# A change to a kernel

A Trainium2 kernel in Tile. Each change is traced through the code before it is run; then its result is given, and at the end why.

## The inputs

From the reference program:

~~~python
D_MODEL = 1024
BATCH = 1
SEQ = 1024
DEPTH = 1
ATTN_WIDTH = D_MODEL // 2
ATTN_HEAD_DIM = 64
ATTN_QK_DIM = ATTN_HEAD_DIM // 2
ATTN_HEADS = ATTN_WIDTH // ATTN_HEAD_DIM
POOL_WIDTH = D_MODEL // 4
POOL_WINDOWS = (2, 4, 8, 16)
POOL_GROUPS = len(POOL_WINDOWS)
POOL_GROUP_DIM = POOL_WIDTH // POOL_GROUPS
CONV_WIDTH = D_MODEL // 4
CONV_GROUPS = 4
CONV_K = 3
MIX_WIDTH = ATTN_WIDTH + POOL_WIDTH + CONV_WIDTH
IN_WIDTH = 3 * ATTN_WIDTH + POOL_WIDTH + 3 * CONV_WIDTH
D_FF = ((8 * D_MODEL // 3 + 255) // 256) * 256
Q_BLOCK = 128
EPS = 1e-6
kernel_name = "hymba_style_diffattn_pool_shortconv_encoder"
_drawn_inputs = setup_inputs
def setup_inputs(seed: int = 0) -> dict:
    key = jax.random.key(seed)
    ks = jax.random.split(key, 20)
    f32 = jnp.float32
    n = lambda k, shape, s: jax.random.normal(k, shape, f32) * s
    return {
        "x": n(ks[0], (BATCH, SEQ, D_MODEL), 1.0),
        "c": n(ks[1], (BATCH, D_MODEL), 1.0),
        "w_ada": n(ks[2], (DEPTH, D_MODEL, 6 * D_MODEL), D_MODEL ** -0.5),
        "b_ada": n(ks[3], (DEPTH, 6 * D_MODEL), 0.02),
        "g_mix": 1.0 + n(ks[4], (DEPTH, D_MODEL), 0.1),
        "w_in": n(ks[5], (DEPTH, D_MODEL, IN_WIDTH), D_MODEL ** -0.5),
        "lambda_q1": n(ks[6], (DEPTH, ATTN_QK_DIM), 0.1),
        "lambda_k1": n(ks[7], (DEPTH, ATTN_QK_DIM), 0.1),
        "lambda_q2": n(ks[8], (DEPTH, ATTN_QK_DIM), 0.1),
        "lambda_k2": n(ks[9], (DEPTH, ATTN_QK_DIM), 0.1),
        "g_subln": 1.0 + n(ks[10], (DEPTH, ATTN_WIDTH), 0.1),
        "w_pool": n(ks[11], (DEPTH, POOL_GROUPS, POOL_GROUP_DIM, POOL_GROUP_DIM), POOL_GROUP_DIM ** -0.5),
        "pool_scale": 1.0 + n(ks[12], (DEPTH, POOL_WIDTH), 0.1),
        "conv_w": n(ks[13], (DEPTH, CONV_K, CONV_WIDTH), 0.5),
        "w_out": n(ks[14], (DEPTH, MIX_WIDTH, D_MODEL), MIX_WIDTH ** -0.5),
        "g_ffn": 1.0 + n(ks[15], (DEPTH, D_MODEL), 0.1),
        "w_gate_up": n(ks[16], (DEPTH, D_MODEL, 2 * D_FF), D_MODEL ** -0.5),
        "w_down": n(ks[17], (DEPTH, D_FF, D_MODEL), D_FF ** -0.5),
        "g_final": 1.0 + n(ks[18], (D_MODEL,), 0.1),
    }
def setup_inputs(seed=0):
    import zlib
    import numpy as np
    out = dict(_drawn_inputs(seed))
    spreads = {}
    factors = {'lambda_q1': 8.0, 'lambda_k1': 8.0, 'lambda_q2': 6.15, 'lambda_k2': 8.0}
    for name, (base, spread) in spreads.items():
        noise = np.random.default_rng([zlib.crc32(name.encode()), seed]).standard_normal(out[name].shape)
        drawn = base * np.exp(spread * noise) if base else spread * noise
        out[name] = __import__('jax').numpy.asarray(drawn.astype(out[name].dtype))
    for name, factor in factors.items():
        out[name] = (out[name] * factor).astype(out[name].dtype)
    return out
~~~

## The kernel

This version passes the check below. Parts that the changes do not touch are left out, as marked.

~~~python
from collections import deque
from contextlib import ExitStack
import concourse.bass as bass
import concourse.tile as tile
from concourse import mybir
from concourse._compat import with_exitstack
F32 = mybir.dt.float32
F32R = mybir.dt.float32r
I32 = mybir.dt.int32
BF16 = mybir.dt.bfloat16
AF = mybir.ActivationFunctionType
ALU = mybir.AluOpType
AX = mybir.AxisListType
PSUM = bass.MemoryType.PSUM
DRAM = bass.MemoryType.DRAM
P = 128
S = 1024
D = 1024
NK = D // P
NH = 8
DQ = 32
DV = 64
DFF = 2816
NF = DFF // P
EPS = 1e-6
LAMBDA_INIT = 0.8 - 0.6
QSCALE = DQ ** -0.5
# ... lines 28 to 34 stand in the diff
    ctx: ExitStack,
    tc: tile.TileContext,
    x, w_ada1, w_ada2, b_ada, w_in, w_pool, w_out, w_gate_up, w_down, g_final,
    vecs, lams4, k_tab, k_diag, k_kb, k_qb,
    out,
):
    nc = tc.nc
    x = x[0]
    out = out[0]
    w_out, w_down, w_pool = w_out[0], w_down[0], w_pool[0]
    f = lambda ap: ap.bitcast(F32)
    const = ctx.enter_context(tc.tile_pool(name="const", bufs=1))
    dram = ctx.enter_context(tc.tile_pool(name="dram", bufs=1, space=DRAM))
    wst = ctx.enter_context(tc.tile_pool(name="wst", bufs=2))
    small = ctx.enter_context(tc.tile_pool(name="small", bufs=4))
    qk_dram = {(a, j): dram.tile([2, P, S], F32R, name=f"{a}_dram{j}") for a in "qk" for j in range(4)}
    x1_dram = dram.tile([8, P, D], F32, name="x1_dram")
    gt_dram = dram.tile([2, D], F32, name="gt_dram")
    t_dram = dram.tile([3, P, 4, S // 2], F32, name="t_dram")
    a_dram = dram.tile([7, NF // 2, P, S // 2], F32, name="a_dram")
    y_dram = dram.tile([NK, P, S], F32, name="y_dram")
# ... lines 56 to 74 left out
    amul = const.tile([P, 2, NK], F32, name="amul")
    gs8 = early.tile([P, 4], F32, name="gs8")
    neglam = early.tile([P, 1], F32, name="neglam")
    psM = ctx.enter_context(tc.tile_pool(name="psM", bufs=2, space=PSUM))
# ... lines 79 to 81 left out
    hpool = hst.enter_context(tc.tile_pool(name="hpool", bufs=1, side="right"))
    hh = [hpool.tile([P, S], F32R, tag=f"hh{k}", name=f"hh{k}") for k in range(NK)]
    hl = [hpool.tile([P, S], F32R, tag=f"hl{k}", name=f"hl{k}") for k in range(NK)]
    def inv_sqrt(dst, v, eng):
# ... lines 86 to 90 left out
        for _ in range(3):
# ... lines 92 to 100 left out
    def inv_rms(dst, s, b):
# ... lines 102 to 105 left out
        ts(v, s, RS / D, b, op0=ALU.mult, op1=ALU.add)
# ... lines 107 to 112 left out
    def gemv_rows(pt, wt, j0, nj):
        for j in range(j0, j0 + nj):
            q = 32 * (j % 4)
            nc.tensor.matmul(pt[q:q + 32, :], cz[:, j, :], wt[:, j - j0, :],
# ... lines 117 to 127 left out
    def prep(src, hi_eng, lo_eng, pool=wst, bufs=2):
        raw = pool.tile([P, NK, P], F32, tag="raw", name="raw", bufs=bufs)
        nc.sync.dma_start(raw, src)
        hi = pool.tile([P, NK, P], F32R, tag="hi", name="whi", bufs=bufs)
        lo = pool.tile([P, NK, P], F32R, tag="lo", name="wlo", bufs=bufs)
        for a, b in ((0, 4), (4, 8)):
            if hi_eng is nc.scalar:
                nc.scalar.copy(hi[:, a:b], raw[:, a:b])
            else:
                hi_eng.tensor_copy(hi[:, a:b], raw[:, a:b])
            lo_eng.tensor_tensor(lo[:, a:b], raw[:, a:b], f(hi[:, a:b]), op=ALU.subtract)
        return hi, lo
    pq = psS.tile([P, S], F32, tag="S", name="pq")
    pk = psS.tile([P, S], F32, tag="S", name="pk")
    with ExitStack() as st:
        sx = st.enter_context(tc.tile_pool(name="sx", bufs=1))
        sw = st.enter_context(tc.tile_pool(name="sw", bufs=2))
        xt, wad = [], {}
        def load_x(u):
            for t in range(4 * u, 4 * u + 4, 2):
                a = sw.tile([P, 2, D], F32, tag="wada", name="x2", bufs=9)
                for i in range(2):
                    nc.sync.dma_start(a[:, i], x[(t + i) * P:(t + i + 1) * P, :])
                    xt.append(a[:, i])
# ... lines 152 to 157 left out
        w0 = [prep(w_in[0], nc.scalar, nc.vector)]
        load_ada(0)
        w0.append(prep(w_in[4], nc.scalar, nc.vector))
# ... lines 161 to 163 left out
        nc.sync.dma_start(lamv.rearrange("p a b -> p (a b)"), lams4.to_broadcast([P, 4 * DQ]))
# ... lines 165 to 168 left out
        xT = sx.tile([P, NK, S], F32, name="xT")
        sqd = sx.tile([P, S], F32, name="sqd")
        def x_root(t0, n):
            sl = slice(t0, t0 + n)
            for t in range(t0, t0 + n):
                nc.scalar.activation(sqd, xt[t], AF.Square, accum_out=ss[:, t:t + 1])
            nc.vector.tensor_scalar(rs[:, sl], ss[:, sl], 1.0 / D, EPS, op0=ALU.mult, op1=ALU.add)
            inv_sqrt(rs2[:, sl], rs[:, sl], nc.vector)
        def x_tile(t):
            nc.vector.tensor_scalar(xt[t], xt[t], rs2[:, t:t + 1], None, op0=ALU.mult)
            for g, (pool, tag) in enumerate(((psM, "mm"), (psT, "pt"))):
# ... lines 180 to 184 left out
                if g == 0:
                    nc.scalar.copy(dst, src)
# ... lines 187 to 189 left out
        def gemv(q):
            pgs[q] = pt = psT.tile([P, 512], F32, tag="pt", name="pg")
            for i, n in enumerate((q, 4 + q)):
# ... lines 193 to 196 left out
        def mod_fin(q):
            rows = sw.tile([P, 512], F32, tag="rows", name="rows", bufs=1)
            nc.scalar.copy(rows, pgs[q])
            cols = row_cols(psT.tile([P, 512], F32, tag="pt", name="pc"), rows)
            for i, n in enumerate((q, 4 + q)):
                sl = slice(2 * n, 2 * n + 2)
# ... lines 203 to 205 left out
        def first_mm(q, u):
            hs = slice(u * 512, u * 512 + 512)
            for k in (2 * q, 2 * q + 1):
                xk = xT[:, k, hs]
                nc.vector.tensor_scalar(xk, xk, amul[:, 0, k:k + 1], modc[:, k:k + 1], op0=ALU.mult, op1=ALU.add)
                nc.scalar.copy(hh[k][:, hs], xk)
                nc.vector.tensor_tensor(hl[k][:, hs], xk, f(hh[k][:, hs]), op=ALU.subtract)
            for (hi, lo), ps in zip(w0, (pq[:, hs], pk[:, hs])):
                for k in (2 * q, 2 * q + 1):
                    for i, (wt, b) in enumerate(((hi, hh), (lo, hh), (hi, hl))):
                        nc.tensor.matmul(ps, wt[:, k, :], b[k][:, hs],
                                         start=(k == 0 and i == 0), stop=(k == NK - 1 and i == 2))
# ... lines 218 to 248 left out
    sp_ = sst.enter_context(tc.tile_pool(name="sp", bufs=1, side="right"))
    def proj_steps(w, done):
        hi, lo = w
        pp = []
        for half in range(2):
            pp.append(psM.tile([P, 512], F32, tag="mm", name=f"pp{half}"))
            hs = slice(half * 512, half * 512 + 512)
# ... lines 256 to 263 left out
    def spill(pair, which, parts, scale):
        th = sp_.tile([P, S], F32R, tag="pU", name="qkh", bufs=1)
        tl = sp_.tile([P, S], F32R, tag="pA", name="qkl", bufs=1)
        for u in range(2):
            hs = slice(u * 512, u * 512 + 512)
# ... lines 269 to 285 left out
    def vdone(pair):
        def fn(pp):
            vT = sp_.tile([P, S], F32, tag="pB", name="vT", bufs=1)
            for u in range(2):
                nc.scalar.copy(vT[:, u * 512:(u + 1) * 512], pp[u])
            def late():
                vn = ap.tile([P, NK, P], F32, tag="vn", name="vn", bufs=2)
                for u in range(2):
                    pt = psM.tile([P, 512], F32, tag="mm", name="ptv")
                    for t in range(4):
                        tt = 4 * u + t
                        nc.tensor.transpose(pt[:, t * P:(t + 1) * P], vT[:, tt * P:(tt + 1) * P], ident)
                    nc.scalar.copy(vn[:, 4 * u:4 * u + 4, :].rearrange("p a b -> p (a b)"), pt)
                vnat[pair] = vn
            return late
        return fn
    def ystore(idx, ap_, lo=0, n=S):
        nc.sync.dma_start(y_dram[idx, :, lo:lo + n], ap_)
    def pooldone(ci):
        def fn(pp):
            W = 1040
            U = sp_.tile([P, W], F32, tag="pU", name="pU", bufs=1)
            A = sp_.tile([P, W], F32, tag="pA", name="pA", bufs=1)
            B = sp_.tile([P, W], F32, tag="pB", name="pB", bufs=1)
            nc.gpsimd.memset(U[:, 0:8], 0.0)
            nc.gpsimd.memset(U[:, 1032:1040], 0.0)
            for u in range(2):
                nc.scalar.copy(U[:, 8 + u * 512:8 + (u + 1) * 512], pp[u])
            g = nc.gpsimd
            g.tensor_tensor(A[:, 1:1039], U[:, 0:1038], U[:, 1:1039], op=ALU.add)
            if ci == 0:
                g.tensor_tensor(B[64:P, 2:1038], A[64:P, 1:1037], A[64:P, 3:1039], op=ALU.add)
            else:
                g.tensor_tensor(B[:, 2:1038], A[:, 1:1037], A[:, 3:1039], op=ALU.add)
                g.tensor_tensor(A[:, 4:1036], B[:, 2:1034], B[:, 6:1038], op=ALU.add)
                g.tensor_tensor(B[64:P, 8:1032], A[64:P, 4:1028], A[64:P, 12:1036], op=ALU.add)
            for pr, T in ((slice(0, 64), A), (slice(64, P), B)):
                for e0, c0 in ((8, 1), (1024, 9)):
                    g.tensor_tensor(T[pr, e0:e0 + 8], T[pr, e0:e0 + 8], cnt[pr, ci, c0:c0 + 8], op=ALU.mult)
                    g.tensor_tensor(U[pr, e0:e0 + 8], T[pr, e0:e0 + 8], U[pr, e0:e0 + 8], op=ALU.subtract)
                nc.vector.scalar_tensor_tensor(U[pr, 16:1024], T[pr, 16:1024], cnt[pr, ci, 0:1], U[pr, 16:1024],
                                       op0=ALU.mult, op1=ALU.subtract)
            wp = sp_.tile([P, P], F32, tag="wp", name="wp", bufs=1)
            nc.gpsimd.memset(wp, 0.0)
            nc.sync.dma_start(wp[0:64, 0:64], w_pool[2 * ci])
            nc.sync.dma_start(wp[64:P, 64:P], w_pool[2 * ci + 1])
            def late():
                for u in range(2):
                    pt = psM.tile([P, 512], F32, tag="mm", name="ptp")
                    nc.tensor.matmul(pt, wp, U[:, 8 + u * 512:8 + (u + 1) * 512], start=True, stop=True)
                    ys = ap.tile([P, 512], F32, tag="ysf", name="ys", bufs=1)
                    nc.scalar.activation(ys, pt, AF.Copy, scale=vcol[:, 68 + ci:69 + ci])
                    ystore(4 + ci, ys, u * 512, 512)
            late.at = 13
            return late
        return fn
    cv = {}
    def conv_c(ci):
        def fn(pp):
            cs = sp_.tile([P, S], F32, tag="pA", name="cs", bufs=1)
            for u in range(2):
                nc.scalar.copy(cs[:, u * 512:(u + 1) * 512], pp[u])
            cv["c"] = cs
        return fn
    def conv_x(ci):
        def fn(pp):
            U = sp_.tile([P, 1026], F32, tag="pU", name="cU", bufs=1)
            nc.gpsimd.memset(U[:, 0:1], 0.0)
            nc.gpsimd.memset(U[:, 1025:1026], 0.0)
            for u in range(2):
                nc.vector.tensor_tensor(U[:, 1 + u * 512:1 + (u + 1) * 512], pp[u],
                                        cv["c"][:, u * 512:(u + 1) * 512], op=ALU.mult)
            t = sp_.tile([P, S], F32, tag="pB", name="ct", bufs=1)
            w = lambda i: vcol[:, 70 + 2 * i + ci:71 + 2 * i + ci]
            nc.scalar.activation(t, U[:, 0:1024], AF.Copy, scale=w(0))
            nc.vector.scalar_tensor_tensor(t, U[:, 1:1025], w(1), t, op0=ALU.mult, op1=ALU.add)
            nc.vector.scalar_tensor_tensor(t, U[:, 2:1026], w(2), t, op0=ALU.mult, op1=ALU.add)
            cv["t"] = t
        return fn
    def conv_b(ci):
        def fn(pp):
            for u in range(2):
                ys = ap.tile([P, 512], F32, tag="ysf", name="ysc", bufs=1)
                nc.vector.tensor_tensor(ys, pp[u], cv["t"][:, u * 512:(u + 1) * 512], op=ALU.mult)
                ystore(6 + ci, ys, u * 512, 512)
        return fn
    ada_rows = {}
    def ada_steps(n, u, wt):
        pt = psM.tile([P, 512], F32, tag="mm", name="pga")
        for j in range(4):
            q = 32 * j
            nc.tensor.matmul(pt[q:q + 32, :], cz[:, 4 * u + j, :], wt[:, j, :],
                             start=True, stop=True, tile_position=(0, q))
        yield GEMV_US
        if u == 0:
            ada_rows[n] = sp_.tile([P, 512], F32, tag="rows", name="rows2", bufs=1)
            nc.scalar.copy(ada_rows[n], pt)
# ... lines 383 to 385 left out
        def late():
            if 6 <= n < 10:
                mod_cols(rows, n, psM, "mm")
            else:
                pb = psM.tile([P, 512], F32, tag="mm", name="pb")
                nc.tensor.matmul(pb[0:1, :], ones, rows, start=True, stop=True)
                r1 = ap.tile([P, 512], F32, tag="ysf", name="row1", bufs=1)
                nc.scalar.copy(r1[0:1, :], pb[0:1, :])
                nc.sync.dma_start(gt_dram[n // 6:n // 6 + 1, (n % 2) * 512:(n % 2) * 512 + 512], r1[0:1, :])
        return late
    def ada_load(n, u):
        wt = sp_.tile([P, 4, 512], F32, tag="wad", name="wada2", bufs=1)
        nc.sync.dma_start(wt, w_ada2[n - 4, u])
        return wt
    yn, ctxs = {}, {}
    def qk(u, p):
# ... lines 402 to 405 left out
        slot = qb % 4
        Q, K = stacks[("q", h)], stacks[("k", h)]
        qs = slice(qb * P, (qb + 1) * P)
        sp = psS.tile([P, S], F32, tag="S", name="sp")
        for half in range(2):
            nc.tensor.matmul(sp[:, half * 512:(half + 1) * 512], Q[:96 + NB, p, qs],
                             K[:96 + NB, p, half * 512:(half + 1) * 512],
                             start=True, stop=(half != qb // 4))
# ... lines 414 to 418 left out
        ctxs[u // 4].setdefault(slot, []).append(e)
    def combine_e(u):
        cx = ctxs[u // 4]
        slot = u % 4
# ... lines 423 to 428 left out
    def transpose_e(u, g):
        cx = ctxs[u // 4]
        slot = u % 4
        E = cx[slot]
        if slot % 2 == 0 and g == 0:
            cx["dt"].append(ap.tile([P, NK, 256], F32, tag="dt", name="dt", bufs=2))
# ... lines 435 to 439 left out
        nc.scalar.copy(dt[:, 4 * g:4 * g + 4, (slot % 2) * P:(slot % 2 + 1) * P],
                       pt.rearrange("p (a b) -> p a b", b=P))
    def tail_av(w):
# ... lines 443 to 447 left out
        for kc in range(NK):
            for sub in range(2):
                nc.tensor.matmul(po[sub * 64:sub * 64 + 64, :256], vn[:, kc, c0:c0 + DV],
                                 cx["dt"][sub][:, kc, :], start=(kc == 0), stop=(kc == NK - 1),
                                 tile_position=(0, sub * 64))
        oT = ap.tile([P, 256], F32, tag="oT", name="oT", bufs=2)
        nc.scalar.copy(oT, po[:, :256])
        cx["oT"] = oT
    def tail_norm(w):
# ... lines 457 to 463 left out
        nc.scalar.copy(o4.rearrange("p (s j) d -> p s j d", s=2),
# ... lines 465 to 479 left out
        nc.vector.tensor_tensor(yn[key][:, :, c0:c0 + DV], o4,
                                rr.unsqueeze(2).to_broadcast([P, 4, DV]), op=ALU.mult)
# ... lines 482 to 487 left out
        py = psT.tile([P, 512], F32, tag="pt", name="py")
# ... lines 489 to 491 left out
        nc.scalar.activation(ys, py, AF.Copy, scale=gs8[:, pair:pair + 1])
        ystore(pair, ys, win * 512, 512)
        y_ready.add((pair, win))
    def job(fc, done):
        def load():
            with tc.high_priority(PRIO_LOAD):
                return prep(w_in[fc], nc.scalar, nc.vector)
        def fin(pp):
            with tc.high_priority(PRIO_DONE):
                return done(pp)
        return load, (lambda w: proj_steps(w, fin))
    def ada_job(n, u):
        return (lambda: ada_load(n, u)), (lambda w: ada_steps(n, u, w))
    def gate_bc(r, gt):
        n = 2 + 3 * r
        m = wst.tile([P, D], F32, tag="lo", name="m_bc")
        nc.sync.dma_start(gt, b_ada[0:1, n * D:(n + 1) * D].to_broadcast([P, D]))
# ... lines 509 to 553 stand in the diff
        y_load(0)
        yield 0.0
    yops, y_ready = {}, set()
    def y_load(t):
        if t in yops or t > 7 or (2, t // 4) not in y_ready:
            return
        pool, ts_ = po_["A"], slice(t * P, (t + 1) * P)
        yr = pool.tile([P, 7, P], F32, tag="yr", name="yr")
        nc.sync.dma_start(yr[:, 0:4], y_dram[4:8, :, ts_].rearrange("k p n -> p k n"))
        nc.sync.dma_start(yr[:, 4:7], y_dram[0:3, :, ts_].rearrange("k p n -> p k n"))
        yh = pool.tile([P, 7, P], F32R, tag="yh", name="yh", bufs=2)
        yl = pool.tile([P, 7, P], F32R, tag="yl", name="yl", bufs=2)
        nc.scalar.copy(yh, yr)
        nc.vector.tensor_tensor(yl, yr, f(yh), op=ALU.subtract)
        yops[t] = yh, yl
    def out_early(t):
        def gen(_):
            y_load(t)
            while t not in yops:
                yield None
                y_load(t)
            yh, yl = yops[t]
            for u in range(2):
                us = slice(u * 512, (u + 1) * 512)
                xt = po_["x"].pop() if po_["x"] else po_["A"].tile([P, 512], F32, tag="xt", name="xt", bufs=3)
                nc.sync.dma_start(xt, x[t * P:(t + 1) * P, us])
                po = psM.tile([P, 512], F32, tag="mm", name="po")
                for j, k in enumerate(K_EARLY):
                    for i, (a, b) in enumerate(((yh, woh), (yl, woh), (yh, wol))):
                        nc.tensor.matmul(po, a[:, j, :], b[k][:, us], start=(j == 0 and i == 0),
                                         stop=(j == 6 and i == 2))
                    if j in (1, 3, 5):
                        if u == 0 and j == 3:
                            y_load(t + 1)
                        yield 6 * MM_US
                nc.vector.tensor_tensor(xt, xt, po, op=ALU.add)
# ... lines 590 to 596 stand in the diff
        pool, cs = po_["A"], slice(g * 512, (g + 1) * 512)
        yr = pool.tile([P, 4, P], F32, tag="yr", name="yr")
        nc.sync.dma_start(yr, y_dram[K_LATE, :, cs].rearrange("p (t n) -> p t n", n=P))
        yh = pool.tile([P, 4, P], F32R, tag="yh", name="yh", bufs=2)
        yl = pool.tile([P, 4, P], F32R, tag="yl", name="yl", bufs=2)
        nc.scalar.copy(yh, yr)
        nc.vector.tensor_tensor(yl, yr, f(yh), op=ALU.subtract)
        for t, xt in zip(range(4 * g, 4 * g + 4), tiles):
            x1t[t] = xt
            nc.sync.dma_start(xt, x1_dram[t])
            for u in range(2):
                us = slice(u * 512, (u + 1) * 512)
                po = psM.tile([P, 512], F32, tag="mm", name="po")
                for i, (a, b) in enumerate(((yh, woh), (yl, woh), (yh, wol))):
                    nc.tensor.matmul(po, a[:, t % 4, :], b[K_LATE][:, us], start=(i == 0), stop=(i == 2))
                nc.vector.tensor_tensor(xt[:, us], xt[:, us], po, op=ALU.add)
            nc.sync.dma_start(x1_dram[t], xt)
    def norm_rows(ts_, junk):
        n = len(ts_)
        s2 = small.tile([P, 4], F32, tag="s2", name="s2")
        for i, t in enumerate(ts_):
            nc.scalar.activation(junk(), x1t[t], AF.Square, accum_out=s2[:, i:i + 1])
        r2 = small.tile([P, 4], F32, tag="r2", name="r2")
        nc.vector.tensor_scalar(s2[:, :n], s2[:, :n], 1.0 / D, EPS, op0=ALU.mult, op1=ALU.add)
        inv_sqrt(r2[:, :n], s2[:, :n], nc.vector)
        for i, t in enumerate(ts_):
            nc.vector.tensor_scalar(x1t[t], x1t[t], r2[:, i:i + 1], None, op0=ALU.mult)
    fill_us = n_proj * 48 * MM_US + len(halves) * GEMV_US + 15 * AV_US + 8 * 42 * MM_US
    state = {"cur": None, "next": None, "late": deque()}
    prog = [0.0]
    def feed():
        if state["next"] is None and jobs:
            load, gen = jobs.popleft()
            state["next"] = gen(load())
    def step():
        if state["cur"] is None:
            feed()
            state["cur"], state["next"] = state["next"], None
            if state["cur"] is None:
                if state["late"]:
                    state["late"].popleft()[1]()
                    return True
                return False
            feed()
        try:
            took = next(state["cur"])
            if took is None:
                return False
            prog[0] += took
            for x in list(state["late"]):
                x[0] -= 1
                if x[0] == 0:
                    state["late"].remove(x)
                    x[1]()
        except StopIteration as e:
            state["cur"] = None
            if e.value:
                state["late"].append([getattr(e.value, "at", 3), e.value])
        return True
# ... lines 656 to 659 left out
    NU = NH * 8
    for _ in range(PRE_STEPS):
        step()
    base = prog[0]
    def pump(c):
        goal = base + (fill_us - base) * c / FILL_END
        while prog[0] < goal and step():
            pass
    order_pe = ExitStack()
    order_pe.enter_context(tc.manual_schedule(engines={mybir.EngineType.PE}))
    for u in range(NU + 5):
        b = u - 1
        live = u < NU
        if live:
            h = u // 8
            if u % 8 == 0 and h + 1 < NH:
                while ("k", (h + 1) // 2) not in spilled:
                    step()
# ... lines 678 to 681 left out
        with tc.high_priority(PRIO_SCORE):
            if 0 <= b < NU:
# ... lines 684 to 694 left out
        with tc.high_priority(PRIO_SCORE):
            if 0 <= b < NU:
                transpose_e(b, 0)
        with tc.high_priority(PRIO_TAIL):
            if b % 4 == 1 and b >= 5:
                tail_norm(b // 4 - 1)
            if b % 4 == 3 and b >= 7:
                tail_y(b // 4 - 1)
        pump(u + 1)
# ... lines 704 to 715 stand in the diff
    fp = fst.enter_context(tc.tile_pool(name="fp", bufs=1))
    psB = ctx.enter_context(tc.tile_pool(name="psB", bufs=1, space=PSUM))
    bm = {n: [fp.tile([P, 4, H], F32R, name=f"{n}{x}") for x in "hl"] for n in ("b11", "b21", "b22", "t1")}
    def split(hi, lo, raw, eng=nc.vector):
        nc.scalar.copy(hi, raw)
        return eng.tensor_tensor(lo, raw, f(hi), op=ALU.subtract)
    def bank():
        return psB.tile([P, H], F32, tag="g", name="g", bufs=6)
    wt, bk = {}, {}
    def w_raw(fi, up):
        raw = (gq if up else wst).tile([P, NK, P], F32, tag="raw", name="raw", bufs=1 if up else 2)
        nc.sync.dma_start(raw, w_gate_up[NF * up + fi])
        return raw
    def w_pair(pool, th, tl, raw, n=NK, bufs=2):
        hi = pool.tile([P, n, P], F32R, tag=th, name=th, bufs=bufs)
        lo = pool.tile([P, n, P], F32R, tag=tl, name=tl, bufs=bufs)
        split(hi, lo, raw)
# ... lines 733 to 739 stand in the diff
        w = wt[fi]
        g, u = w["g"], w["u"]
        a = gr.tile([P, NK, P], F32, tag="sr", name="s12", bufs=2)
        nc.gpsimd.tensor_tensor(a[:, 0:4], u[:, 0:4], u[:, 4:8], op=ALU.add)
        nc.vector.tensor_tensor(a[:, 4:8], a[:, 0:4], g[:, 0:4], op=ALU.subtract)
        w["s2"] = a[:, 4:8]
        w["s12"] = w_pair(gr, "h2", "l2", a)
    def w_s34(fi):
        w = wt[fi]
        g, u = w["g"], w["u"]
        b = gr.tile([P, NK, P], F32, tag="sr", name="s34", bufs=2)
        nc.gpsimd.tensor_tensor(b[:, 0:4], g[:, 0:4], u[:, 0:4], op=ALU.subtract)
        nc.vector.tensor_tensor(b[:, 4:8], g[:, 4:8], w["s2"], op=ALU.subtract)
        w["s34"] = w_pair(gq, "h3", "l3", b, bufs=1)
    def w_a22(fi):
        w, u = wt[fi], wt[fi]["u"]
        w["a22"] = w_pair(gp, "h4", "l4", u[:, 4:8], 4, 1)
    def prod(ps, w, k0, b, first, last, cs=slice(0, H)):
        hi, lo = w
        bh, bl = bm[b]
        for k in range(4):
            for i, (x, y) in enumerate(((hi, bh), (lo, bh), (hi, bl))):
                nc.tensor.matmul(ps[:, cs], x[:, k0 + k, :], y[:, k, cs],
                                 start=(first and k == 0 and i == 0), stop=(last and k == 3 and i == 2))
    def full(w, k0, b):
        ps = bank()
        prod(ps, w, k0, b, True, True)
        return ps
    with ExitStack() as st:
        op = st.enter_context(tc.tile_pool(name="op", bufs=1))
        for k in range(NK):
            nc.vector.scalar_tensor_tensor(amul[:, 1, k:k + 1], modc[:, 32 + k:33 + k], 1.0,
                                           vcol[:, 56 + k:57 + k], op0=ALU.add, op1=ALU.mult)
# ... lines 773 to 779 stand in the diff
                    k = 4 * u + b
                    nc.tensor.transpose(pt[:, b * P:(b + 1) * P], xh[:, k * P:(k + 1) * P], ident)
                for b in range(4):
                    k = 4 * u + b
                    if u and t < 4:
                        nc.vector.tensor_scalar(ht[:, k, :], pt[:, b * P:(b + 1) * P], amul[:, 1, k:k + 1],
                                                modc[:, 24 + k:25 + k], op0=ALU.mult, op1=ALU.add)
                        continue
                    nc.scalar.activation(ht[:, k, :], pt[:, b * P:(b + 1) * P], AF.Identity,
                                         scale=amul[:, 1, k:k + 1], bias=modc[:, 24 + k:25 + k])
            hts[t] = ht
            if t < 4:
# ... lines 792 to 799 stand in the diff
            b11, b21, b12, b22 = ha[:, 0:4], ha[:, 4:8], hb[:, 0:4], hb[:, 4:8]
            ge = nc.gpsimd if j < 3 else nc.vector
            nc.vector.tensor_tensor(b11, b12, b11, op=ALU.subtract)
            for n, raw in (("t1", b11), ("b22", b22)):
                split(bm[n][0][:, :, cs], bm[n][1][:, :, cs], raw)
            ge.tensor_tensor(b12, b22, b12, op=ALU.subtract)
            nc.vector.tensor_tensor(b22, b22, b11, op=ALU.subtract)
            ge.tensor_tensor(b21, b21, b22, op=ALU.subtract)
            for i, raw in enumerate((b22, b12, b21)):
                if j < 3:
                    nc.sync.dma_start(t_dram[i, :, :, cs], raw)
# ... lines 811 to 826 stand in the diff
        gq = gst.enter_context(tc.tile_pool(name="gq", bufs=1, side="right"))
        gt2 = gr.tile([P, D], F32, name="gt2")
        w_up(0)
# ... lines 830 to 837 stand in the diff
            split(bm[n][0][:, :, part], bm[n][1][:, :, part], f(bm[n][1][:, :, part]))
        t_split("t2")
        t_split("t3")
        t_split("t4")
        w_s34(0)
    gp = fst.enter_context(tc.tile_pool(name="gp", bufs=1))
    ev = {}
    def tmp(n):
        return gp.tile([P, H], F32, tag=n, name=n)
    def add(d, a, b, op=ALU.add):
# ... lines 848 to 850 left out
    def s1(fi, ps=None):
        w = wt[fi]
        e = ev[fi] = {n: tmp(n) for n in ("t0", "c11", "x", "p5")}
        ps = ps or (full(w["a1"], 0, "b11"), full(w["a1"], 4, "b21"))
        nc.scalar.copy(e["t0"], ps[0])
        add(e["c11"], e["t0"], ps[1])
        nc.scalar.activation(e["c11"], e["c11"], AF.Silu)
    def s2(fi):
        w, e = wt[fi], ev[fi]
        act = gp.tile([P, S], F32, tag="act", name="act", bufs=2)
        c12, c22 = act[:, :H], act[:, H:]
        nc.scalar.copy(e["p5"], full(w["s12"], 0, "t1"))
        add(e["x"], e["t0"], full(w["s12"], 4, "t2"))
        add(c12, e["x"], full(w["s34"], 4, "b22"))
        add_p(c12, c12, e["p5"])
        nc.scalar.activation(c12, c12, AF.Silu)
        add(e["x"], e["x"], full(w["s34"], 0, "t3"))
        add_p(c22, e["x"], e["p5"])
        add_p(c22, c22, c12, ALU.mult)
        add(e["x"], e["x"], full(w["a22"], 0, "t4"))
        add(c12, e["c11"], e["x"], ALU.mult)
        m = fi // 2
        if fi % 2 == 0:
# ... lines 874 to 881 left out
        add_p(ss[:, 1], ss[:, 0], a11, ALU.subtract)
        add_p(ss[:, 2], c12, ss[:, 1], ALU.subtract)
        add_p(a21, a11, a21, ALU.subtract)
# ... lines 885 to 887 left out
    for fi in range(NF):
        s1(fi, bk.get(fi))
        s2(fi)
        if fi == 0:
# ... lines 892 to 895 left out
        if fi + 2 < NF:
            w_first(fi + 2)
            w_up(fi + 2)
            w_s12(fi + 2)
            w_s34(fi + 2)
            w_a22(fi + 2)
    gate_bc(1, gt2)
    gst.close()
    NM = NF // 2
    wd = w_down.rearrange("(m two p) n -> two p m n", two=2, p=P)
    B, late = {}, deque()
    def a_in(i, m, n):
        if i:
            raw = B["rq"].tile([P, 2, H], F32, tag="araw", name="araw", bufs=3)[:, :n]
        else:
            raw = gr.tile([P, 2, H], F32, tag="sr", name="araw", bufs=2)[:, :n]
        B["in"] = nc.sync.dma_start(raw, a_dram[i, m:m + n].rearrange("m p n -> p m n"))
        return raw
    def pair(pool, th, tl, raw, n):
        if n < 2:
            hi, lo = (B["rq"].tile([P, 1, H], F32R, tag="1" + t, name="s" + t) for t in (th, tl))
        else:
            hi, lo = (pool.tile([P, 2, H], F32R, tag=t, name="s" + t, bufs=2) for t in (th, tl))
        B["lo"] = split(hi, lo, raw)
        return hi, lo
    def b_load(dst, i, j, m, n):
        nc.sync.dma_start(dst, wd[i, :, m:m + n, j * H:(j + 1) * H])
    def down_mm(acc, t, i, a, b, first, last):
        (ah, al), (dh, dl) = a, b
        ts_ = slice(t * P, (t + 1) * P)
        for c, (x, y) in enumerate(((ah, dh), (al, dh), (ah, dl))):
            nc.tensor.matmul(acc, x[:, i, ts_], y[:, i], start=first and c == 0, stop=last and c == 2)
    ms = [(m, min(2, NM - m)) for m in range(0, NM, 2)]
    def down(ai, get, acc, done=None, nt=0):
        held = []
        for m, n in ms:
            a = a_in(ai, m, n)
            b = get(m, n)
            ops = pair(gr, "h2", "l2", a, n), pair(wst, "hi", "lo", b, n)
            left = (NM - m + 1) // 2
            for _ in range(-(-len(late) // left)):
                late.popleft()()
            if m + 2 * nt >= NM:
                held.append((m, n, ops))
# ... lines 940 to 943 left out
        for t in range(4):
# ... lines 945 to 947 left out
            if done:
                done(t)
    def banks(lo):
        if lo:
            return [psM.tile([P, H], F32, tag="mm", name="acc") for _ in range(2)] + [bank(), bank()]
        return [bank() for _ in range(4)]
    def open_blocks():
        fst.close()
        rp = ctx.enter_context(tc.tile_pool(name="rp", bufs=1))
        rq = B["rq"] = ctx.enter_context(tc.tile_pool(name="rq", bufs=1, side="right"))
# ... lines 958 to 962 left out
        B["ca"] = rp.tile([P, 4, D], F32, name="ca")
        B["u"] = rq.tile([P, 4, H], F32, name="u")
        B["g"] = rp.tile([P, D], F32, name="gfin")
# ... lines 966 to 973 left out
    def get_t2(m, n):
        with tc.issue_after(B["lo"].ins):
            add(blk("22", m, n), blk("22", m, n), blk("12", m, n), ALU.subtract)
            add(blk("11", m, n), blk("22", m, n), blk("11", m, n), ALU.subtract)
        return blk("22", m, n)
    def get_t1(m, n):
        with tc.issue_after(B["lo"].ins):
            add(blk("21", m, n), blk("22", m, n), blk("21", m, n), ALU.subtract)
# ... lines 982 to 986 left out
    def pre_12(m, n):
# ... lines 988 to 990 left out
        add(blk("12", m, n), blk("12", m, n), blk("11", m, n), ALU.subtract)
# ... lines 992 to 998 left out
    def get_11(m, n):
        if m == 2:
            open_blocks()
        if m < 2:
            raw = wst.tile([P, 2, H], F32, tag="raw", name="rawd")[:, :n]
        else:
            raw = blk("11", m, n)
        b_load(raw, 0, 0, m, n)
# ... lines 1007 to 1013 left out
        return raw
# ... lines 1015 to 1018 left out
    def after(fn, acc):
        for t in range(4):
            late.append(lambda t=t: fn(t, acc[t]))
    def ev1(t, acc):
        nc.scalar.copy(us[:, t], acc)
    lo_h, hi_h = slice(0, H), slice(H, D)
    def gated(dst, sl, x1):
        add(dst[:, sl], dst[:, sl], gt2[:, sl], ALU.mult)
        add(dst[:, sl], dst[:, sl], x1[:, sl])
    def x1_in(t):
        xr = B["rq"].tile([P, D], F32, tag="xr", name="xr", bufs=2)
# ... lines 1030 to 1035 left out
    def ev3(t, acc):
        nc.scalar.copy(ca[:, t, H:], acc)
# ... lines 1038 to 1146 left out
        for ci in range(2):
# ... lines 1148 to 1155 left out
def kernel(**inputs):
# ... lines 1157 to 1163 left out
    for name, a in _arrays(inputs).items():
        arrays[f"in_{name}_dram"] = a
        args.append(nc.dram_tensor(f"in_{name}_dram", a.shape, _mybir.dt.from_np(a.dtype), kind="ExternalInput").ap())
    for i, (shape, dtype) in enumerate(_OUTS):
        dt = _mybir.dt.from_np(_np.dtype(dtype))
        args.append(nc.dram_tensor(f"out_{i}_dram", shape, dt, kind="ExternalOutput").ap())
# ... lines 1170 to 1173 left out
~~~

## The check

Each version is built for the chip and then run in the instruction-level simulator with its race detector on. The run must end, and the outputs must be finite and agree with the reference within bounds. A version can fail by a data race, a semaphore race, a deadlock, NaN or inf, wrong values, a read of memory that it has not written, or a refusal by the build. The simulator fills memory that was never written with NaN and refuses most reads of bytes that still belong to an earlier tile. Tile gives a tile its slot at its first write; tiles of one tag take their slots in the order in which the code first writes them, while other ready work may be reordered; a deadlock over slots is found when the kernel is built.

## Change 1, to the kernel above

~~~diff
--- before.py
+++ after.py
@@ -28,7 +28,8 @@
 WINDOWS = (2, 4, 8, 16)
 NB = 24
 PRIO_START, PRIO_SCORE, PRIO_TAIL, PRIO_LOAD, PRIO_DONE = 50, 70, 75, 0, 0
-PRE_STEPS, FILL_END = 14, 66
+HT_BUFS = 7
+PRE_STEPS, FILL_END = 14, 69.5
 MM_US, AV_US, GEMV_US = 0.232, 3.8, 1.3
 @with_exitstack
 def kernel_body(
@@ -509,45 +510,72 @@
         nc.sync.dma_start(m, gt_dram[r:r + 1, :].to_broadcast([P, D]))
         nc.vector.tensor_tensor(gt, gt, m, op=ALU.add)
         return gt
+    def conv_jobs(ci):
+        jobs.append(job(16 + ci, conv_c(ci)))
+        jobs.append(job(18 + ci, conv_x(ci)))
+        jobs.append(job(14 + ci, conv_b(ci)))
+    def last_job(fc, done):
+        def load():
+            w = prep(w_in[fc], nc.scalar, nc.vector)
+            gt, m = (sp_.tile([P, 1040], F32, tag=g, name=n, bufs=1)[:, :D] for g, n in (("pU", "gt1"), ("pA", "m1")))
+            nc.sync.dma_start(gt, b_ada[0:1, 2 * D:3 * D].to_broadcast([P, D]))
+            nc.sync.dma_start(m, gt_dram[0:1, :].to_broadcast([P, D]))
+            nc.gpsimd.tensor_tensor(gt, gt, m, op=ALU.add)
+            gates[0] = gt
+            for i in range(3):
+                wo_raw(i)
+            return w
+        def gen(w):
+            hi, lo = w
+            pp = [psM.tile([P, 512], F32, tag="mm", name=f"pp{half}") for half in range(2)]
+            for k in range(NK):
+                for half in range(2):
+                    hs = slice(half * 512, half * 512 + 512)
+                    for i, (a, b) in enumerate(((hi, hh), (lo, hh), (hi, hl))):
+                        nc.tensor.matmul(pp[half], a[:, k, :], b[k][:, hs],
+                                         start=(k == 0 and i == 0), stop=(k == NK - 1 and i == 2))
+                yield 6 * MM_US
+                if k:
+                    wo_split(k - 1)
+            return done(pp)
+        return load, gen
     jobs = [job(8, vdone(0))]
     for j in range(1, 4):
         jobs.append(job(j, lambda pp, j=j: spill(j, "q", pp, QSCALE)))
         jobs.append(job(4 + j, lambda pp, j=j: spill(j, "k", pp, 1.0)))
-        if j < 3:
-            jobs.append(job(11 + j, pooldone(j - 1)))
+        if j == 3:
+            break
+        jobs.append(job(11 + j, pooldone(j - 1)))
         jobs.append(job(8 + j, vdone(j)))
-        if j < 3:
-            jobs.append(job(15 + j, conv_c(j - 1)))
-            jobs.append(job(17 + j, conv_x(j - 1)))
-            jobs.append(job(13 + j, conv_b(j - 1)))
+        if j == 1:
+            conv_jobs(0)
+    conv_jobs(1)
+    jobs.append(last_job(11, vdone(3)))
     n_proj = len(jobs)
     halves = [ada_job(n, u) for n in range(4, 12) for u in range(2)]
-    first = n_proj - len(halves)
-    jobs = deque(y for i, x in enumerate(jobs) for y in ([x] if i < first else [x, halves[i - first]]))
+    first = n_proj - len(halves) - 1
+    jobs = deque(y for i, x in enumerate(jobs) for y in ([halves[i - first], x] if 0 <= i - first < len(halves) else [x]))
     woh, wol, wor = {}, {}, {}
     K_EARLY, K_LATE = (4, 5, 6, 7, 0, 1, 2), 3
     gates = {}
-    def wo_raw(k):
-        raw = wor[k] = wst.tile([P, D], F32, tag=("raw", "hi", "lo", "raw")[len(wor) % 4], name="wor")
-        nc.sync.dma_start(raw, w_out[k * P:(k + 1) * P, :])
-        nc.vector.tensor_tensor(raw, raw, gates[0], op=ALU.mult)
-    def wo_split(k):
-        if k not in wor:
-            wo_raw(k)
-        woh[k] = hpool.tile([P, D], F32R, tag=f"hh{k}", name=f"woh{k}")
-        wol[k] = hpool.tile([P, D], F32R, tag=f"hl{k}", name=f"wol{k}")
-        nc.scalar.copy(woh[k], wor[k])
-        nc.vector.tensor_tensor(wol[k], wor[k], f(woh[k]), op=ALU.subtract)
+    K_OUT = K_EARLY + (K_LATE,)
+    def wo_raw(i):
+        raw = wor[i] = wst.tile([P, D], F32, tag=("raw", "hi", "lo")[i % 3], name="wor")
+        nc.sync.dma_start(raw, w_out[K_OUT[i] * P:(K_OUT[i] + 1) * P, :])
+        nc.gpsimd.tensor_tensor(raw, raw, gates[0], op=ALU.mult)
+    def wo_split(i):
+        k = K_OUT[i]
+        woh[k] = hpool.tile([P, D], F32R, tag=f"hh{i}", name=f"woh{k}")
+        wol[k] = hpool.tile([P, D], F32R, tag=f"hl{i}", name=f"wol{k}")
+        nc.scalar.copy(woh[k], wor[i])
+        nc.vector.tensor_tensor(wol[k], wor[i], f(woh[k]), op=ALU.subtract)
+        if i + 3 < NK:
+            wo_raw(i + 3)
     po_ = {}
-    def switch_load():
-        gates[0] = gate_bc(0, sp_.tile([P, 1040], F32, tag="pU", name="gt1", bufs=1)[:, :D])
-        for k in K_EARLY[:3]:
-            wo_raw(k)
     def switch_steps(_):
         while state["late"]:
             state["late"].popleft()[1]()
-        for k in K_EARLY + (K_LATE,):
-            wo_split(k)
+        wo_split(7)
         sst.close()
         po_["A"] = hst.enter_context(tc.tile_pool(name="opA", bufs=1, side="right"))
         po_["x"] = [po_["A"].tile([P, 512], F32, tag="xt", name="xt", bufs=3)]
@@ -590,7 +618,7 @@
                 nc.sync.dma_start(x1_dram[t, :, us], xt)
                 yield 3 * MM_US
         return (lambda: None), gen
-    jobs.append((switch_load, switch_steps))
+    jobs.append((lambda: None, switch_steps))
     jobs.extend(out_early(t) for t in range(8))
     x1t = {}
     def x1_rows(g, tiles):
@@ -704,12 +732,11 @@
         with tc.high_priority(PRIO_SCORE):
             if 0 <= b < NU:
                 transpose_e(b, 1)
-        if u == NU + 3:
-            while step():
-                pass
-            x1_rows(0, [wst.tile([P, D], F32, tag=g, name="x1") for g in ("raw", "hi", "lo", "raw")])
+        if u == NU + 2:
+            x1_rows(0, [wst.tile([P, D], F32, tag=g, name="x1") for g in ("hi", "lo", "hi", "lo")])
             norm_rows(range(4), lambda: ap.tile([P, S], F32, tag="E", name="junk", bufs=5))
-    order_pe.close()
+    while step():
+        pass
     est.close()
     H = S // 2
     fst = ExitStack()
@@ -733,7 +760,7 @@
         return hi, lo
     def w_first(fi):
         g = w_raw(fi, 0)
-        wt[fi] = {"g": g, "a1": w_pair(wst, "hi", "lo", g)}
+        wt[fi] = {"g": g, "a1": None if fi == 2 else w_pair(wst, "hi", "lo", g)}
     def w_up(fi):
         wt[fi]["u"] = w_raw(fi, 1)
     def w_s12(fi):
@@ -773,7 +800,7 @@
         hts = {}
         def transpose2(t):
             xh = x1t[t]
-            ht = op.tile([P, NK, P], F32, tag="ht", name="ht", bufs=5)
+            ht = op.tile([P, NK, P], F32, tag="ht", name="ht", bufs=HT_BUFS)
             for u in range(2):
                 pt = psM.tile([P, H], F32, tag="mm", name="pth")
                 for b in range(4):
@@ -792,8 +819,6 @@
                 cs = slice(t * P, (t + 1) * P)
                 for n, raw in (("b11", ht[:, 0:4]), ("b21", ht[:, 4:8])):
                     split(bm[n][0][:, :, cs], bm[n][1][:, :, cs], raw)
-            else:
-                combine(t - 4)
         def combine(j):
             cs = slice(j * P, (j + 1) * P)
             ha, hb = hts[j], hts[j + 4]
@@ -811,16 +836,30 @@
                 else:
                     n = f"t{i + 2}"
                     split(bm[n][0][:, :, cs], bm[n][1][:, :, cs], raw)
-        x1_rows(1, [hpool.tile([P, D], F32, tag=f"hh{k}", name="x1") for k in (4, 5)] +
-                [op.tile([P, D], F32, tag="x1", name="x1", bufs=2) for _ in range(2)])
-        for t in range(4):
-            transpose2(t)
-        for fi in range(2):
-            w_first(fi)
-            bk[fi] = full(wt[fi]["a1"], 0, "b11"), full(wt[fi]["a1"], 4, "b21")
+        w_first(0)
+        transpose2(0)
+        transpose2(1)
+        w_first(1)
+        transpose2(2)
+        transpose2(3)
+        x1_rows(1, [hpool.tile([P, D], F32, tag=f"hh{k}", name="x1") for k in range(4)])
         norm_rows((4, 5, 6, 7), lambda: hpool.tile([P, D], F32, tag="hh6", name="junk"))
-        for t in (4, 5, 6):
-            transpose2(t)
+        g2, h2, l2 = (hpool.tile([P, NK, P], d, tag=f"hl{i}", name=f"w2{i}") for i, d in ((4, F32), (5, F32R), (6, F32R)))
+        nc.sync.dma_start(g2, w_gate_up[2])
+        bk[0] = full(wt[0]["a1"], 0, "b11"), full(wt[0]["a1"], 4, "b21")
+        transpose2(4)
+        combine(0)
+        first = full(wt[1]["a1"], 0, "b11")
+        split(h2, l2, g2)
+        transpose2(5)
+        combine(1)
+        bk[1] = first, full(wt[1]["a1"], 4, "b21")
+        transpose2(6)
+        combine(2)
+        first = full((h2, l2), 0, "b11")
+        transpose2(7)
+        bk[2] = first, full((h2, l2), 4, "b21")
+        order_pe.close()
         hst.close()
         gr = ctx.enter_context(tc.tile_pool(name="gr", bufs=1, side="right"))
         gst = ExitStack()
@@ -830,8 +869,8 @@
         part = slice(0, 3 * P)
         for n in ("t2", "t3", "t4"):
             bm[n] = [gq.tile([P, 4, H], F32R, name=f"{n}{x}") for x in "hl"]
+        combine(3)
         w_s12(0)
-        transpose2(7)
         for n in ("t2", "t3", "t4"):
             nc.sync.dma_start(f(bm[n][1][:, :, part]), t_dram[int(n[1]) - 2, :, :, part])
         def t_split(n):
~~~

### Trace

1. The hunks in order.
 - Constants: `HT_BUFS = 7`, and `FILL_END` goes from 66 to 69.5.
 - Jobs: conv jobs move, `last_job(11, vdone(3))` ends the projections and carries `wo_raw`/`wo_split`; gate tiles sit in `sp_` tags `pU`/`pA`; `woh`/`wol` go to `hh{i}`/`hl{i}` by position in `K_OUT`.
 - `switch_load` is gone; `switch_steps` splits only index 7.
 - Main loop: `x1_rows(0)` moves to `u == NU + 2`, in wst `hi`,`lo`,`hi`,`lo`. The `while step(): pass` in front of it moves after the loop, and `order_pe.close()` moves to just before `hst.close()`.
 - FFN start: `w_first(2)` makes no `a1`; `ht` gets 7 buffers; `x1_rows(1)` uses `hh0..3`; `g2,h2,l2` use `hl4..6`; `bk[2]` is added; `combine` calls move.

2. Job order. There are 18 projections: v0, q1, k1, pool0, v1, three conv, q2, k2, pool1, v2, q3, k3, three conv, v3. With 16 halves, `first` = 18-16-1 = 1, so halves 0..15 precede jobs 1..16 and `last_job` (index 17) stands alone. `gt_dram[0]` comes from n = 4, 5, the first four halves, whose `late` calls run long before `last_job`'s load. The gate read therefore follows its writes.

3. Does `pU` clash? Pool1's `U` is read by a late at 13 yields: 1 (ada) + 8 (v2) + 1 + 3 of q3's 8. That is emitted before q3's `spill` takes `pU`. `gt1` follows conv_x(1), which has finished when conv_b(1) becomes current. Closed.

4. `last_job` slots. `wo_split(k - 1)` at k = 1..7 covers i = 0..6. It writes `hh{i}` only after projection step i, the last reader of `hh[i]`. `wor[4]` takes a `hi` slot freed by `wor[1]` or by the job's own `hi`; the remaining projection matmuls wait for neither. `wo_raw(7)` comes from `wo_split(4)`, and index 7 is split in `switch_steps` before `sst.close()`. The new multiplies are GpSimd on SBUF, which is legal. Closed.

5. Is `vnat[3]` ready for window 12? `tail_norm` has w = b//4-1, so window 12 begins at b = 52, u = 53. `fill_us` = 18*48*0.232 + 16*1.3 + 15*3.8 + 8*42*0.232 = 200.4 + 20.8 + 57 + 78.0 = 356.2. Fourteen pre-steps give base = 11 yields*1.392 + 1.3 = 16.6. `pump(53)` aims at 16.6 + 339.6*53/69.5 = 275.6. Finishing v3 needs 200.4 + 20.8 + 12 windows*3.8 = 266.8, so `switch_steps` drains v3's late in time.

6. What has been emitted when `x1_rows(0)` runs at u = 66? `pump(67)` aims at 16.6 + 339.6*67/69.5 = 344.0. The lines that add AV time to `prog` are left out; `fill_us` budgets 15 of them, so the matching count is 15, or 16 with window 15. Each `out_early` yields 42*0.232 = 9.74. With 15 AVs, work through `out_early(5)` totals 356.2 - 19.5 = 336.7, so the pump stops 7.66 into `out_early(6)`. With 16 AVs it stops 4.18 into it. `x1_dram[0..3]` and `woh[3]` are therefore written, and y_dram[3] window 0 was stored at b = 63. No unwritten read arises here.

7. Are there free `yh`/`yl` slots at that point? Both tags have `bufs=2` in `po_["A"]`. `out_early(6)` calls `y_load(t + 1)` at `u == 0 and j == 3`, before its 2.78 yield. At either stopping point `yops[7]` is therefore already loaded while `yops[6]` still has matmuls to be emitted. Slot one holds t = 6 and slot two holds t = 7.

8. `x1_rows(0)` then writes `yh = pool.tile([P, 4, P], F32R, tag="yh", ... bufs=2)`, a third live tile. It needs the release of `yops[6]` or `yops[7]`. Their remaining readers are the `nc.tensor.matmul(po, a[:, j, :], b[k][:, us]` calls emitted by the pumps of u = 67 and u = 68 and the drain after the loop.

9. Could TensorE run those readers first? `order_pe.enter_context(tc.manual_schedule(engines={mybir.EngineType.PE}))` is still open here, since the call stands inside the main loop. TensorE keeps code order, so `x1_rows(0)`'s matmuls precede the rest of `out_early(6)`. They need the new `yh`; `yh` needs a slot; the slot needs the later matmuls. That is a cycle. Reordering ScalarE or VectorE cannot break it. The removed `while step(): pass` was what made sure that every `out_early` reader had been emitted ahead of this call.

10. Which count would avoid it? If AV time were never added, `prog` would top out near 299 and the pump would drain everything; an entry in `fill_us` for work that never counts would then be odd. With 14 AVs the stop falls inside `out_early(7)`, leaving one slot. The budget of 15 points to neither.

11. FFN start, wst. `w_first(0)`'s `hi` and `lo` wait for `x1t[0]` and `x1t[1]`; those are read by `transpose2(0)` and `transpose2(1)`, which wait for no `a1`. `w_first(1)` takes `x1t[2]` and `x1t[3]` likewise. The first matmul on `a1` follows all four transposes, so no cycle forms.

12. FFN start, the rest. `ht` 7*4 KiB equals the old 5*4 plus two 4 KiB x1 tiles. The eighth `ht` waits for `combine(0)`, emitted earlier. `bk` holds 6 of 6 `g` banks; `s1(0)` frees two before `s2(0)` asks for one. `hh0..3` and `hl4..6` held early `wo` blocks, all read by then, while `x1_rows(1)` reads `hh7`/`hl7`. `s1(2)` takes `bk[2]`, so the missing `a1` is never read.

13. Forecast: the build should find a slot deadlock, with `x1_rows(0)`'s third `yh` waiting behind its own matmuls in the fixed TensorE order. The left-out AV accounting is the main doubt; the other new accesses close.

Verdict before the run: it deadlocks (chance of passing: 27 in 100).

### Result

The version deadlocked.

~~~text
DeadlockException: Deadlock detected!
Tile w24_6013 (needed by I-6016, InstDMACopy from kernel.py::848) is waiting for a slot of tag 'hl4' of pool 'hpool' (bufs=1); all of that tag's slots are held by wol0_4476.
Tile raw_6373 (needed by I-6374, InstDMACopy from kernel.py::754) is waiting for a slot of tag 'raw' (without tag= or offset=, a tile's tag is its name) of pool 'wst' (bufs=2); all of that tag's slots are held by raw_5823, raw_5875.
Tile hi_5825 (needed by I-5827, InstTensorCopy from kernel.py::747) is waiting for a slot of tag 'hi' (without tag= or offset=, a tile's tag is its name) of pool 'wst' (bufs=2); all of that tag's slots are held by x1_5617, x1_5619.
Tile x1_5927 (needed by I-5937, InstDMACopy from kernel.py::634) is waiting for a slot of tag 'hh0' of pool 'hpool' (bufs=1); all of that tag's slots are held by woh4_4329.
Tile xt_5768 (needed by I-5769, InstDMACopy from kernel.py::607) is waiting for a slot of tag 'xt' (without tag= or offset=, a tile's tag is its name) of pool 'opA' (bufs=3); all of that tag's slots are held by xt_5589, xt_5708, xt_5742.
Tile x1_5928 (needed by I-5949, InstDMACopy from kernel.py::634) is waiting for a slot of tag 'hh1' of pool 'hpool' (bufs=1); all of that tag's slots are held by woh5_4375.
Tile yh_5623 (needed by I-5625, InstTensorCopy from kernel.py::630) is waiting for a slot of tag 'yh' (without tag= or offset=, a tile's tag is its name) of pool 'opA' (bufs=2); all of that tag's slots are held by yh_5470, yh_5607.
If the tiles on a line above must be live at the same time, raise bufs= for their tag or give some of them another tag.
  line 1209, in kernel: with _tile.TileContext(nc) as tc:
~~~

## Trying a fix

Steps 7 to 9 found this fault: yh_5623 is the third live yh, behind yh_5470 (t = 6) and yh_5607 (t = 7). In x1_rows(0), wst's two raw slots are free and can hold both operands; x1_rows(1) must stay in opA, since w_first keeps raw.

~~~diff
--- before.py
+++ after.py
@@ -626,6 +626,10 @@
         yr = pool.tile([P, 4, P], F32, tag="yr", name="yr")
         nc.sync.dma_start(yr, y_dram[K_LATE, :, cs].rearrange("p (t n) -> p t n", n=P))
-        yh = pool.tile([P, 4, P], F32R, tag="yh", name="yh", bufs=2)
-        yl = pool.tile([P, 4, P], F32R, tag="yl", name="yl", bufs=2)
+        if g == 0:
+            yh = wst.tile([P, 4, P], F32R, tag="raw", name="yh")
+            yl = wst.tile([P, 4, P], F32R, tag="raw", name="yl")
+        else:
+            yh = pool.tile([P, 4, P], F32R, tag="yh", name="yh", bufs=2)
+            yl = pool.tile([P, 4, P], F32R, tag="yl", name="yl", bufs=2)
         nc.scalar.copy(yh, yr)
         nc.vector.tensor_tensor(yl, yr, f(yh), op=ALU.subtract)
~~~

The 2 KiB operands fit 4 KiB raw slots, whose wo blocks were read by earlier splits, and w_first needs raw only after these matmuls. No pool grows. The open po of out_early(6) leaves one psM slot, enough for x1_rows(0) to take its eight po tiles in turn. The main risk is a second fault at the FFN start or in left-out lines that this deadlock hid. Chance of passing: 82 in 100.

The patched version passed the check.

The run confirms that `raw` slots for `x1_rows(0)` cure the fault; the patched version was not run on a chip. No line of the change is undone, and `opA` keeps its size. The first two `w_first` loads into `raw` now wait for `x1_rows(0)`'s readers of `yh` and `yl`. "must stay in opA" is too strong: `hl0` to `hl2` of `hpool` are also free by `x1_rows(1)`.

## Why change 1 failed

The deciding rule is that a slot is freed only after its tile's last access, here its last reader. The message shows which tiles hold the slots; the fixed TensorE order that turns the wait into a cycle is in the code, through `order_pe`. Before the change, `while step(): pass` stood directly before `x1_rows(0)`, so each `out_early` matmul had been emitted ahead of the call and both slots could be freed. The message's other lines are likely consequences: the run shows none of them once the `yh` wait is gone.

On a chip. The build stops while the instructions are being ordered, so no program exists and nothing reaches a chip.

The trace in hindsight. Steps 7 to 9 decided it, and they hold. The recounts hold too: 356.2 in total, 16.6 at the base, a goal of 344.0, stops 7.66 or 4.18 into `out_early(6)`, and 14 AVs ending in `out_early(7)`. Steps 5, 6 and 10 rested on the left-out line that adds AV time to `prog`. The tile ids settle where the pump stopped: the three `xt` tiles numbered after `yh_5623` put the stop in the first half of `out_early(6)`, which fits 4.18, so likely 16 AVs counted. Steps 11 and 12 named no second fault, and the patched version met none in the check.

To carry over. When a call is moved ahead of the drain of a software-pipelined generator while an engine is held to code order, count the live tiles of each shared tag at the new point, prefetched ones included, and check that each tile the call takes finds a slot that is free or that can be freed without a reader which that engine must run after the call's own instructions.
